# A change to a kernel

A Trainium2 kernel in raw Bass. Each change is traced through the code before it is run; then its result is given, and at the end why.

## The inputs

From the reference program:

~~~python
D_MODEL = 2048
BATCH = 1
SEQ = 256
DEPTH = 1
N_MIXERS = 3
D_FF = 4 * D_MODEL
D_PLE = 256
NORM_EPS = 1e-6
LN_EPS = 1e-5
NEG = -1e30
NSA_HEADS = 16
NSA_KV_HEADS = 4
NSA_HPG = NSA_HEADS // NSA_KV_HEADS
NSA_HEAD_DIM = D_MODEL // NSA_HEADS
NSA_CMP_LEN = 32
NSA_CMP_STRIDE = 16
NSA_CMP_HIDDEN = NSA_HEAD_DIM
NSA_SEL_LEN = 64
NSA_SEL_TOPK = 16
NSA_SEL_LOCAL = 2
NSA_WINDOW = 512
NSA_Q_BLOCK = 32
NSA_FORCE = 1e9
NSA_IN_WIDTH = NSA_HEADS * NSA_HEAD_DIM + 6 * NSA_KV_HEADS * NSA_HEAD_DIM + 3 * NSA_HEADS
CONV_WIDTH = 31
CONV_INNER = D_MODEL
GLA_HEADS = 4
GLA_DK = D_MODEL // 2 // GLA_HEADS
GLA_DV = D_MODEL // GLA_HEADS
GLA_GATE_RANK = 16
GLA_GATE_NORM = 16.0
GLA_CHUNK = 64
GLA_IN_WIDTH = 2 * GLA_HEADS * GLA_DK + 2 * GLA_HEADS * GLA_DV + GLA_GATE_RANK
N_MIXERS_2 = 4
HEAD_DIM = 64
N_HEADS = D_MODEL // HEAD_DIM
N_KV_HEADS = N_HEADS // 4
GQA_GROUP = N_HEADS // N_KV_HEADS
WINDOW = 128
Q_BLOCK = 128
DIFF_HEADS = D_MODEL // (2 * HEAD_DIM)
def setup_inputs(seed=0):
    out = dict(first_inputs(seed))
    for name, value in second_inputs(seed + 1).items():
        if name != "x":
            out[name + "_2"] = value
    return out
def setup_inputs(seed=0):
    import zlib
    import numpy as np
    out = dict(_drawn_inputs(seed))
    spreads = {}
    factors = {'norm_mix': 6.166,
     'norm_ffn': 9.225,
     'norm_ple': 200.0,
     'nsa_cmp_pos_k': 22.749,
     'nsa_cmp_pos_v': 35.265,
     'swa_sinks_2': 3.333,
     'p': 8.0,
     'ple_w_proj': 8.0,
     'ple_w_gate': 8.0}
    for name, (base, spread) in spreads.items():
        noise = np.random.default_rng([zlib.crc32(name.encode()), seed]).standard_normal(out[name].shape)
        drawn = base * np.exp(spread * noise) if base else spread * noise
        out[name] = __import__('jax').numpy.asarray(drawn.astype(out[name].dtype))
    for name, factor in factors.items():
        out[name] = (out[name] * factor).astype(out[name].dtype)
    return out
~~~

## The kernel

This version passes the check below. Parts that the changes do not touch are left out, as marked.

~~~python
from contextlib import ExitStack
import numpy as np
P = 128
S = 256
D = 2048
DT = D // P
QT = S // P
EPS = 1e-6
NEG = -1e30
HEADS, KVG, HPG = 16, 4, 4
CL, CS = 32, 16
NCMP = (S - CL) // CS + 1
NPAD = 32
NB = KVG * NCMP
D_FF = 8192
CH = 16
FF_CHUNKS = D_FF // P // CH
D_PLE = 256
SWA_HEADS, SWA_KV, HD = 32, 8, 64
WIN = 128
PAIRS = SWA_KV // 2
D_FF2 = 5632
FF2_T = D_FF2 // P
CHUNKS2 = [16, 16, 12]
NBUCK, MAXD = 32, 128
# ... lines 26 to 34 stand in the diff
BLK = 8
PW = BLK * P
STAGES = [("kv", 16, 16), ("q", 16, 16), ("cv", 4, 32), ("misc", 3, 2), ("vb", 2, 16), ("wo", 16, 16)]
for _c in range(FF_CHUNKS):
# ... lines 39 to 45 stand in the diff
NZ = {"gate": 0, "cv": 0, "vb": 0, "v2": 0, "misc": 1, "proj": 0, "wo2": 0, "dn0": 0, "dn1": 0, "dn2": 0}
_p = _u = _z = 0
for _name, _n, _k in STAGES:
    PB[_name], UB[_name], ZB[_name] = _p, _u, _z
# ... lines 50 to 56 stand in the diff
    _z += NZ.get(_name, _n)
NPIECE = _p
UB["end"] = _u
def columns(widths):
    at, out = 0, {}
# ... lines 62 to 64 left out
    return out, at
CO, NCONST = columns([("ident", P), ("mask", 2 * P), ("cmask", QT * CS), ("cvalid", QT * CS), ("sel", NB)])
# ... lines 67 to 73 stand in the diff
        js = range(g, min(g + 4, n))
        cuts = first if g // 4 < mixed else ((0, K),)
        out += [(j, k) for a, b in cuts for j in js for k in range(a, b or K)]
    return out
def ends(n, K, mixed=0, **first):
    at = {}
    for b, (j, k) in enumerate(order(n, K, mixed, **first)):
        if k == K - 1:
            at.setdefault(b // BLK, []).append(j)
    return at
# ... lines 84 to 90 left out
SWA_PIECES = 40
# ... lines 92 to 94 left out
class Steps:
    def __init__(self, eng, sem, base=0):
        self.eng, self.sem, self.n = eng, sem, base
    def __call__(self, ins):
# ... lines 99 to 105 stand in the diff
    ALU, ACT = mybir.AluOpType, mybir.ActivationFunctionType
    AX = mybir.AxisListType.X
    ds = bass.ds
    bias_rows = nc.dram_tensor("bias_rows", [SWA_HEADS, RB], F32)
    with ExitStack() as ctx:
        def sb(name, shape, dt=F32):
            return ctx.enter_context(nc.sbuf_tensor(name, shape, dt))
        def sem(name):
            return ctx.enter_context(nc.semaphore(name))
        raw = sb("raw", [P, SLOTS, PW])
        wboth = sb("wboth", [P, 2, SLOTS, PW], FR)
        whi, wlo = wboth[:, 0, :, :], wboth[:, 1, :, :]
        x = sb("x", [P, DT, S])
        A = sb("A", [P, DT, 2, S], FR)
# ... lines 120 to 125 left out
        Sm = sb("Sm", [P, 3 * 8 * P])
# ... lines 127 to 129 left out
        par = sb("par", [P, NPAR])
        ones = sb("ones", [P, P])
# ... lines 132 to 138 stand in the diff
        psum = [ctx.enter_context(nc.psum_tensor(f"bank{i}", [P, 512], F32)) for i in range(8)]
        bflat = bias[:, :, :, :].rearrange("p m a b -> p (m a b)")
# ... lines 141 to 143 left out
        zr, sq = ring(bflat, 0), ring(bflat, 4 * S, 8)
        tA, tB, tC = ring(Sm, 0), ring(Sm, 4 * S), ring(Sm, 8 * S)
        ub, c0 = ring(ptf, 0, 4, S + 4), ring(ptf, 4 * (S + 4), 2)
        sq2 = ring(ptf, 0)
        acc2, rs2 = tC[:, 0, :], tC[:, 1, :]
# ... lines 149 to 157 left out
        cprob = Sm[:, 0:512].rearrange("p (t h n) -> p t h n", t=QT, h=HEADS)
        cpad = Sm[:, 1024:2048].rearrange("p (t r g n) -> p t r g n", t=QT, r=HPG, g=KVG)
# ... lines 160 to 165 stand in the diff
        csum = zr[0:2 * NB, 0:2, 0:P]
        gT = zr[0:3 * HEADS, 2, :]
        sel = con[0:2 * NB, CO["sel"][0]:CO["sel"][1]]
        ident = con[:, CO["ident"][0]:CO["ident"][1]]
        mask = con[:, CO["mask"][0]:CO["mask"][1]]
        rs2b, rs3 = vN[:, QT, 0:S], vN[:, QT, S:2 * S]
# ... lines 172 to 174 left out
        def gain(name, t):
            return par[:, ds(PO[name][0] + t, 1)]
        def tile(buf, t):
            return buf[:, ds(t, 1), :].rearrange("p a b -> p (a b)")
# ... lines 179 to 181 left out
        hi_ready, lo_ready = sem("hi_ready"), sem("lo_ready")
        piece_used = sem("piece_used")
        z_ready = sem("z_ready")
# ... lines 185 to 191 left out
        acc_step = sem("acc_step")
        acc2_step = sem("acc2_step")
        acc_zero = sem("acc_zero")
        sum_ready, sum_step, var_ready, root_ready, rs_ready = (
            sem(n) for n in ("sum_ready", "sum_step", "var_ready", "root_ready", "rs_ready"))
        rs_turned, rcol_ready = sem("rs_turned"), sem("rcol_ready")
# ... lines 198 to 206 left out
        swa = {n: sem(f"swa_{n}") for n in (
            "scores", "max", "step", "shift", "sinkdiff", "exp", "sinkexp", "inverse", "scaled",
            "turned", "pt_act", "pt_dve", "o_done", "o_hi", "o_ready")}
        bias_in = [sem(f"bias_in{i}") for i in range(4)]
        wo_hi, wo_sq, a1_ready = sem("wo_hi"), sem("wo_sq"), sem("a1_ready")
        ff_relu, ff_hi, ff_step, ff_ready = sem("ff_relu"), sem("ff_hi"), sem("ff_step"), sem("ff_ready")
# ... lines 213 to 232 stand in the diff
            t, e0, e1 = BLOCKS[n % 3]
            return n // 3, t, e0, e1, Sm[:, n % 3 * 8 * P:(n % 3 + 1) * 8 * P].rearrange("p (e k) -> p e k", e=e1 - e0)
# ... lines 235 to 281 left out
        def _(pe):
# ... lines 283 to 333 left out
            def norm(name, bank=4, parts=(acc[:, :],)):
                pe.wait_ge(acc_step, ACC0[name] + NACC.get(name, DT))
                if acc2 in parts:
                    pe.wait_ge(acc2_step, ACC2[name])
# ... lines 338 to 347 stand in the diff
                    pe.wait_ge(z_ready, u + t + 1)
                for k in range(DT):
# ... lines 350 to 412 left out
            def project(st, it, **more):
                units(it * 8 + PB[st], PB[st], it * 4 + UB[st], UB[st], 4, DT, lambda j, k: A[:, k, :, :],
                      (lambda k: (a0_ready, k + 1)) if st == "kv" else None, **more)
            project("kv", 0, mixed=1, between={NORM_AT["kv"]: lambda: norm("kv")})
# ... lines 417 to 423 stand in the diff
                b, l0 = divmod(i * BLK, CL)
                piece = PB["cv"] + 2 * i
                pe.wait_ge(lo_ready, piece + 1)
# ... lines 427 to 522 left out
            def norms_k2():
                norm("k2")
# ... lines 525 to 531 stand in the diff
                nk = (t + 1) * P
                if n == 0:
                    pe.wait_ge(z_ready, 4 + UB["q2"])
# ... lines 535 to 567 left out
            def swa_after(i):
                for n in swa_due("out", i):
                    swa_output(n)
                for n in swa_due("turn", i):
                    swa_turn(n)
                for n in swa_due("score", i):
# ... lines 574 to 590 stand in the diff
                def hidden2(it, **more):
# ... lines 592 to 600 stand in the diff
                    s0 = PB[dn] + f * n // 2
# ... lines 602 to 604 left out
                    def rows_of(k, t):
                        s, w = (s0 + k // 2) % SLOTS, slice(k % 2 * WIDE, k % 2 * WIDE + WIDE)
                        tok = slice(t * P, t * P + P)
                        bank = psum[(u0 + t) % 4]
                        nc.tensor.matmul(bank[:, :], H[:, k, 0, tok], whi[:, s, w], start=(k == 0), stop=False)
                        nc.tensor.matmul(bank[:, :], H[:, k, 0, tok], wlo[:, s, w], start=False, stop=False)
                        return nc.tensor.matmul(bank[:, :], H[:, k, 1, tok], whi[:, s, w], start=False, stop=(k == n - 1))
                    final = n < CH and it * 2 + f == 3
                    for k in range(FIN_SPLIT if final else n):
                        pe.wait_ge(up_ready, t0 + k + 1)
                        if k % 2 == 0:
                            pe.wait_ge(lo_ready, p + (k // 2 + 1))
                        for t in range(QT):
# ... lines 618 to 625 stand in the diff
                                pe.wait_ge(lo_ready, p + (k // 2 + 1))
                            last = rows_of(k, 0)
                        last.then_inc(dn_half, 1)
                        for k in range(FIN_SPLIT, n):
# ... lines 630 to 645 stand in the diff
                            down2(it, f)
# ... lines 647 to 652 left out
        def _(dve):
            V = nc.vector
            dve.sem_inc(z_ready, 4)
            def split_lo(i, s):
# ... lines 657 to 664 stand in the diff
                        split_lo(p + q, (p0 + q) % SLOTS)
# ... lines 666 to 689 left out
            def rsqrt(dst, var, n):
                dve.wait_ge(root_ready, n)
                steps(V.reciprocal(dst, dst))
                steps(V.scalar_tensor_tensor(var, var, -0.5, dst, ALU.mult, ALU.mult))
                steps(V.tensor_tensor(var, var, dst, ALU.mult))
                return V.scalar_tensor_tensor(dst, var, 1.5, dst, ALU.add, ALU.mult)
            def norm(dst, n):
                dve.wait_ge(sum_ready, n)
                V.tensor_scalar(acc[:, :], psum[4][:, 0:S], 1.0 / D, EPS, ALU.mult, ALU.add).then_inc(var_ready, 1)
# ... lines 699 to 706 stand in the diff
                for t in range(QT):
                    V.tensor_scalar(vN[:, v0 + t, :], psum[(u + t) % 4][:, :], rcol[:, t:t + 1], None,
                                    ALU.mult).then_inc(z_ready, 1)
# ... lines 710 to 716 left out
            def norm_lo(dst, name, hi_sem, ready):
                def late(t, i):
                    dve.wait_ge(hi_sem, i + 1)
                    V.scalar_tensor_tensor(part(dst, t, 1), tile(x, t), gain(name, t) if name else gg[:, ds(t, 1)],
                                           part(dst, t, 0).bitcast(F32), ALU.mult, ALU.subtract).then_inc(ready, 1)
                return late
# ... lines 723 to 767 left out
            V.tensor_tensor(gg[:, :], par[:, PO["g_fin"][0]:PO["g_fin"][1]], par[:, PO["g0"][0]:PO["g0"][1]],
                            ALU.mult).then_inc(gg_ready, 1)
# ... lines 770 to 929 left out
                return V.tensor_tensor(zr[:, j % 4, :], psum[(UB["gate"] + j) % 4][:, 0:S], rs[:, :], ALU.mult)
# ... lines 931 to 933 left out
            def norms_k2():
# ... lines 935 to 941 left out
                dve.wait_ge(rs_ready, 5)
                V.tensor_scalar(rs2b, rs[:, :], float(HD) ** -0.5, None, ALU.mult).then_inc(rs_ready, 1)
# ... lines 944 to 951 stand in the diff
                c = slice(8 * t + e0, 8 * t + e1)
# ... lines 953 to 976 left out
            def swa_lo(n):
                g, t, _, _, _ = swa_block(n)
# ... lines 979 to 987 stand in the diff
                    swa_copy(n)
# ... lines 989 to 996 left out
                if i < 32 and i % 2:
                    j = i // 2
                    dve.wait_ge(piece_used, p + SLOTS + i + 1)
# ... lines 1000 to 1030 stand in the diff
                V.scalar_tensor_tensor(tA[:, slot, :], ub[:, slot, 1:S + 1], w[1], c0[:, slot % 2, :], ALU.mult,
                                       ALU.add).then_inc(up_step, 1)
# ... lines 1033 to 1035 left out
            t0 = 0
            for c, n in enumerate(CHUNKS2):
# ... lines 1038 to 1053 stand in the diff
                    for t in range(QT):
                        dst = yN[:, t, ds((it * 2 + f) * WIDE, WIDE)]
                        bank = psum[(UB[dn] + 2 * f + t) % 4][:, :]
# ... lines 1057 to 1073 left out
                else:
                    for it in range(2):
                        down2(it, AHEAD * it)
# ... lines 1077 to 1083 stand in the diff
                if t == 0:
                    dve.wait_ge(dn_half, 1)
# ... lines 1086 to 1088 left out
                dve.wait_ge(z_ready, 4 + UB["end"] - 1 + t)
                V.tensor_tensor(lastg[:, t, :], yN[:, t, w], g3row[:, w], ALU.mult).then_inc(dn_scaled, 1)
# ... lines 1091 to 1098 stand in the diff
                for f in range(4):
                    w = slice(f * WIDE, f * WIDE + WIDE)
# ... lines 1101 to 1103 left out
        def _(act):
            C = nc.scalar
            def warm(function):
                C.activation(scratch[:, :], ones[:, 0:1], function)
            def split_hi(i, s, lap):
                act.wait_ge(raw_landed[s], lap)
                act.wait_ge(piece_used, i + 1)
                C.copy(whi[:, s, :], raw[:, s, :]).then_inc(hi_ready, 1)
# ... lines 1112 to 1119 stand in the diff
                        split(p, p0, q, count, it)
                    if q - LEAD - 1 in between:
                        between[q - LEAD - 1]()
                    for step, behind in ((late, lag), (each, 1)):
                        if step:
                            for j in at.get(q - LEAD - behind - hold, []):
                                if hold == 0 or j < 4:
                                    step(j)
                            for j in at.get(q - LEAD - behind, []):
                                if hold and j >= 4:
                                    step(j)
# ... lines 1131 to 1168 left out
            def root(n, dst, var=acc[:, :]):
                act.wait_ge(var_ready, n)
                C.activation(dst, var, ACT.Sqrt).then_inc(root_ready, 1)
# ... lines 1172 to 1266 left out
                C.activation(sq2[:, j % 4, :], tile(x, j), ACT.Square, scale=gain("g_fin", j)).then_inc(ple_sq, 1)
# ... lines 1268 to 1294 left out
            def swa_copy(n):
                act.wait_ge(swa["turned"], 2 * n + 1)
                C.copy(swa_turned_to(n, 0), psum[6][:, :].rearrange("p (e q) -> p e q", e=4)).then_inc(swa["pt_act"], 1)
            def swa_hi(n):
# ... lines 1299 to 1308 stand in the diff
                    split(PB["q2"], PB["q2"], i + LEAD, 0, 0)
                for n in swa_due("copy", i):
                    swa_copy(n)
                for n in swa_due("hi", i):
# ... lines 1313 to 1334 stand in the diff
                def tap(j):
                    act.wait_ge(z_used, 4 + ZB[up] + j + 1)
                    C.activation(c0[:, j % 2, :], ub[:, j % 4, 0:S], ACT.Copy,
                                 scale=par[:, ds(PO["conv"][0] + 3 * (2 * t0 + j), 1)]).then_inc(up_c0, 1)
                def tail(j):
                    if j % 2 == 0:
                        act.wait_ge(up_conv, 2 * t0 + j + 1)
                        C.activation(tC[:, j % 4, :], tB[:, j % 4, :], ACT.Sigmoid).then_inc(up_sig, 1)
                    else:
# ... lines 1344 to 1380 stand in the diff
            G = nc.gpsimd
            pool.sem_inc(z_used, 4)
            G.memset(ones[:, :], 1.0).then_inc(ones_set, 1)
            def add_acc(dst, src, n):
                pool.wait_ge(acc_step, n)
                G.tensor_tensor(dst, dst, src, ALU.add).then_inc(acc_step, 1)
# ... lines 1387 to 1468 left out
            for i in range(SWA_PIECES):
                if i < 32 and i % 2:
# ... lines 1471 to 1497 stand in the diff
                def preact(j):
# ... lines 1499 to 1527 left out
def tiled(w, mixed=0, **first):
    k, n = w.shape
    tiles = w.reshape(k // P, P, n // P, P).transpose(2, 0, 1, 3)
    return ordered(tiles, mixed, **first)
def ordered(tiles, mixed, **first):
    unit, kt = zip(*order(*tiles.shape[:2], mixed, **first))
    return tiles[list(unit), list(kt)]
def kernel(**inp):
# ... lines 1536 to 1544 left out
    def rows(w):
        k, n = w.shape
        return w.reshape(k // P, P, n // WIDE, 4, P).transpose(2, 0, 3, 1, 4).reshape(-1, P, P)
# ... lines 1548 to 1551 left out
    stream = [tiled(kc, 1), tiled(vc), tiled(ks), tiled(kw), tiled(w_in[:, :D]),  in_turn,
              misc.reshape(P, BLK, P).transpose(1, 0, 2), rows(vw), tiled(a["nsa_w_out"][0], 1)]
# ... lines 1554 to 1559 left out
    swa = a["swa_w_in_2"][0]
# ... lines 1561 to 1572 stand in the diff
    q = np.arange(P)
    causal = np.where(q[None, :] <= q[:, None], 0, NEG)
    tok = np.arange(S).reshape(QT, P, 1)
    n = np.arange(CS)
    valid = (n * CS + CL - 1 <= tok) & (n < NCMP)
    consts = np.concatenate([np.eye(P), np.zeros((P, P)), causal, np.where(valid, 0, NEG).transpose(1, 0, 2).reshape(P, -1),
# ... lines 1579 to 1586 left out
    setup = np.concatenate([onehot, band, a["rel_bias_table_2"]], axis=1)
# ... lines 1588 to 1590 left out
    g2 = a["norm_g_2"][0]
    params = np.concatenate([col(a["norm_mix"][0]), col(a["norm_ffn"][0]), col(a["norm_ple"][0]), col(a["norm_final"]),
                             col(g2[0]), col(g2[1]), col(g2[2]), col(g2[3]), conv, a["nsa_cmp_pos_k"][0].T,
                             a["nsa_cmp_pos_v"][0].T, np.broadcast_to(sinks, (P, SWA_HEADS))], axis=1)
# ... lines 1595 to 1601 stand in the diff
    F32 = mybir.dt.float32
# ... lines 1603 to 1607 left out
~~~

## The check

Each version is built for the chip and then run in the instruction-level simulator with its race detector on. The run must end, and the outputs must be finite and agree with the reference within bounds. A version can fail by a data race, a semaphore race, a deadlock, NaN or inf, wrong values, a read of memory that it has not written, or a refusal by the build. The simulator fills memory that was never written with NaN and refuses most reads of bytes that still belong to an earlier tile.

## Change 1, to the kernel above

~~~diff
--- before.py
+++ after.py
@@ -26,9 +26,9 @@
 RB = 384
 FIRST_SPLITS = [1, 3, 6, 9, 13, 17]
 FIRST_LAG = 6
-POST_SPLITS = [8, 11, 14, 17]
 WIDE = 4 * P
 FIN_SPLIT = 4
+POST_SPLIT = 8
 SLOTS = 4
 LEAD = 3
 AHEAD = LEAD + 2
@@ -39,7 +39,7 @@
     if _c == FF_CHUNKS - 1:
         STAGES += [("proj", 16, 2)]
     STAGES += [(f"ff{_c}", CH, 16), (f"fd{_c}", 16, CH)]
-STAGES += [("gate", 16, 16), ("k2", 4, 16), ("v2", 2, 16), ("q2", 16, 16), ("wo2", 16, 16)]
+STAGES += [("gate", 16, 16), ("k2", 4, 16), ("v2", 2, 16), ("q2", 16, 16), ("wo2", 8, 16)]
 for _c, _n in enumerate(CHUNKS2):
     STAGES += [(f"up{_c}", 2 * _n, 16), (f"dn{_c}", 8, _n)]
 PB, UB, ZB = {}, {}, {}
@@ -50,7 +50,7 @@
     _blocks = _n * _k
     if _name in ("vb", "v2"):
         _blocks = _n // 2 * 4 * 16
-    if _name[:2] == "dn":
+    if _name[:2] == "dn" or _name == "wo2":
         _blocks = 16 * _k
     _p += 1 if _name == "misc" else _blocks // BLK
     _u += _n
@@ -67,7 +67,7 @@
 SO, NSETUP = columns([("onehot", RB), ("band", RB), ("table", SWA_HEADS)])
 PO, NPAR = columns([("g_mix", DT), ("g_ffn", DT), ("g_ple", DT), ("g_fin", DT), ("g0", DT), ("g1", DT), ("g2", DT),
                     ("g3", DT), ("conv", 3 * 2 * FF2_T), ("pos_k", CL), ("pos_v", CL), ("sink", SWA_HEADS)])
-LATE_LAST = ((0, 12), (12, DT))
+BY_TILE = tuple((k, k + 1) for k in range(12)) + ((12, DT),)
 def order(n, K, mixed=0, first=((0, 4), (4, 8), (8, None))):
     out = []
     for g in range(0, n, 4):
@@ -99,7 +99,7 @@
         self.n = self.n + 1
         ins.then_inc(self.sem, 1)
         self.eng.wait_ge(self.sem, self.n)
-def program(nc, xT, pT, wstream, consts, setup, params, grow, out):
+def program(nc, xT, pT, wstream, consts, setup, params, grows, out):
     import concourse.bass as bass
     from concourse import mybir
     F32, FR = mybir.dt.float32, mybir.dt.float32r
@@ -132,7 +132,7 @@
         scratch = sb("scratch", [P, 1])
         acc = sb("acc", [P, S])
         rs = sb("rs", [P, S])
-        rcol = sb("rcol", [P, QT])
+        rcol = sb("rcol", [P, 2 * QT])
         gg = sb("gg", [P, DT])
         gts = sb("gts", [P, QT, 3 * HEADS])
         small = sb("small", [P, 6, 16])
@@ -160,6 +160,9 @@
         yN = y[:, :, :].rearrange("p a b -> p (a b)").rearrange("p (t d) -> p t d", t=QT)
         xN = [kT[:, :, :, :].rearrange("p b g t -> p (b g t)"), vN[:, :, :].rearrange("p t d -> p (t d)")]
         g3row = bflat[:, 4 * S:4 * S + D]
+        gfrow, g1row = bflat[:, 0:D], Sm[:, 0:D]
+        junk = Sm[:, D:D + QT * WIDE].rearrange("p (t c) -> p t c", t=QT)
+        xssq, xvar, xrs = small[:, 3, 0:8].rearrange("p (t f) -> p t f", t=QT), small[:, 4, 0:QT], small[:, 5, 0:QT]
         lastg = Sm[:, 0:QT * WIDE].rearrange("p (t c) -> p t c", t=QT)
         ssq, fvar, frs = small[:, 0, 0:8].rearrange("p (t f) -> p t f", t=QT), small[:, 1, 0:QT], small[:, 2, 0:QT]
         mx, nmx, sums, esk, tot, coef = (small[:, i, :] for i in range(6))
@@ -213,20 +216,21 @@
         fd_hi, fd_sq, a2_ready = sem("fd_hi"), sem("fd_sq"), sem("a2_ready")
         ple_sig, ple_step, ple_x, ple_hi, ple_sq, a3_ready = (
             sem(n) for n in ("ple_sig", "ple_step", "ple_x", "ple_hi", "ple_sq", "a3_ready"))
-        xn_ready = sem("xn_ready")
-        wo2_sq = sem("wo2_sq")
-        post_t, post_x, post_hi, post_sq, a4_ready = (sem(n) for n in ("post_t", "post_x", "post_hi", "post_sq", "a4_ready"))
+        in_gf, in_g1 = sem("in_gf"), sem("in_g1")
+        wo2_half, wo2_sq, post_step, post_rs = (sem(n) for n in ("wo2_half", "wo2_sq", "post_step", "post_rs"))
+        post_x, post_turned, post_hi, post_sq, a4_ready = (sem(n) for n in ("post_x", "post_turned", "post_hi", "post_sq", "a4_ready"))
+        diag_ready = sem("diag_ready")
         up_c0, up_step, up_conv, up_sig, up_gated, up_h, up_hi, up_ready = (
             sem(n) for n in ("up_c0", "up_step", "up_conv", "up_sig", "up_gated", "up_h", "up_hi", "up_ready"))
         dn_sq, dn_scaled, x_turned, x_copied, in_g3 = (sem(n) for n in ("dn_sq", "dn_scaled", "x_turned", "x_copied", "in_g3"))
         dn_pooled = sem("dn_pooled")
         fin_step, fin_rs, fin_out, out_done = (sem(n) for n in ("fin_step", "fin_rs", "fin_out", "out_done"))
         dn_half = sem("dn_half")
-        NORMS = ["kv", "ff0", "gate", "k2", "post", "up0"]
-        NACC = {"up0": DT // 2}
+        NORMS = ["kv", "ff0", "gate", "k2"]
+        NACC = {}
         ACC0 = {n: sum(NACC.get(m, DT) for m in NORMS[:i]) for i, n in enumerate(NORMS)}
-        ACC2 = {"k2": DT + 1, "up0": DT + DT // 2 + 1}
-        NORM_AT = {"kv": 6, "ff0": 1, "gate": 3, "k2": 3, "up0": 7}
+        ACC2 = {"k2": DT + 1}
+        NORM_AT = {"kv": 6, "ff0": 1, "gate": 3, "k2": 3, "up0": 6}
         BLOCKS = [(0, 0, 8), (1, 0, 4), (1, 4, 8)]
         NBLOCK = 3 * KVG
         def att_block(n):
@@ -338,10 +342,10 @@
                 for i, src in enumerate(parts):
                     last = nc.tensor.matmul(psum[bank][:, 0:S], ones[:, :], src, start=(i == 0), stop=(i == len(parts) - 1))
                 last.then_inc(sum_ready, 1)
-            def turn_rs(i):
+            def turn_rs(i, *rows):
                 pe.wait_ge(rs_ready, i)
-                for t in range(QT):
-                    last = nc.tensor.transpose(psum[6][:, t * P:t * P + P], rs[:, t * P:t * P + P], ident)
+                for t in range(QT * len(rows)):
+                    last = nc.tensor.transpose(psum[6][:, t * P:t * P + P], rows[t // QT][:, t % QT * P:t % QT * P + P], ident)
                 last.then_inc(rs_turned, 1)
             def natural(p, u, src, between={}, pitch=1):
                 for t in range(QT):
@@ -417,7 +421,7 @@
             with pe.Fori(1, 4) as it:
                 project("kv", it)
             pe.wait_ge(in_k, 16)
-            turn_rs(1)
+            turn_rs(1, rs)
             with pe.Fori(0, 4) as it:
                 project("q", it)
             def compress(i):
@@ -525,7 +529,7 @@
                 norm("k2", 5, (acc2,))
             units(PB["k2"], PB["k2"], UB["k2"], UB["k2"], 4, DT, lambda j, k: H[:, k, :, :], lambda k: (a3_ready, k + 1),
                   between={NORM_AT["k2"]: norms_k2}, mixed=1)
-            turn_rs(5)
+            turn_rs(5, rs, rs3)
             natural(PB["v2"], UB["v2"], H)
             def swa_scores(n):
                 g, t, e0, e1, _ = swa_block(n)
@@ -574,17 +578,70 @@
                     swa_scores(n)
             units(PB["q2"], PB["q2"], UB["q2"], UB["q2"], 16, DT, lambda j, k: H[:, k, :, :], banks=2,
                   between={q: lambda q=q: swa_after(q) for q in range(32)})
-            def out2(it, **more):
-                units(it * 8 + PB["wo2"], PB["wo2"], it * 4 + UB["wo2"], UB["wo2"], 4, DT, lambda j, k: A[:, k, :, :],
-                      lambda k: (swa["o_ready"], k // HPG * 2 + 2), **more)
-            def out2_bank(j):
-                pe.wait_ge(z_ready, 4 + UB["wo2"] + min(j - 1, 0))
-                if j >= 2:
+            def turn_x(i):
+                if i >= 4:
+                    pe.wait_ge(x_copied, i - 3)
+                for d in range(4):
+                    last = nc.tensor.transpose(psum[4 + i % 4][:, d * P:d * P + P], x[:, i // QT * 4 + d, i % QT * P:i % QT * P + P], ident)
+                last.then_inc(x_turned, 1)
+            def out2(f):
+                p = PB["wo2"] + 8 * f
+                def rows_of(k, t):
+                    s, w = (p + k // 2) % SLOTS, slice(k % 2 * WIDE, k % 2 * WIDE + WIDE)
+                    tok = slice(t * P, t * P + P)
+                    bank = psum[(UB["wo2"] + 2 * f + t) % 4]
+                    nc.tensor.matmul(bank[:, :], A[:, k, 0, tok], whi[:, s, w], start=(k == 0), stop=False)
+                    nc.tensor.matmul(bank[:, :], A[:, k, 0, tok], wlo[:, s, w], start=False, stop=False)
+                    return nc.tensor.matmul(bank[:, :], A[:, k, 1, tok], whi[:, s, w], start=False, stop=(k == DT - 1))
+                if f == 0:
+                    pe.wait_ge(z_ready, 4 + UB["wo2"])
+                elif f == 1:
                     pe.wait_ge(swa["shift"], NBLOCK)
-            out2(0, mixed=1, first=LATE_LAST, free=out2_bank, between={q: lambda q=q: swa_after(32 + q) for q in range(6)})
-            with pe.Fori(1, 4) as it:
-                out2(it)
-            norm("post")
+                else:
+                    pe.wait_ge(z_ready, UB["wo2"] + 2 * f + QT)
+                for k in range(POST_SPLIT if f == 3 else DT):
+                    if f == 0:
+                        pe.wait_ge(swa["o_ready"], k // HPG * 2 + 2)
+                    if k % 2 == 0:
+                        pe.wait_ge(lo_ready, p + k // 2 + 1)
+                    for t in range(QT):
+                        last = rows_of(k, t)
+                    if k % 2 == 1:
+                        last.then_inc(piece_used, 1)
+                        if f == 0:
+                            swa_after(32 + k // 2)
+                        elif f < 3 and 2 <= k // 2 < 6:
+                            turn_x(4 * (f - 1) + k // 2 - 2)
+                if f == 3:
+                    for k in range(POST_SPLIT, DT):
+                        if k % 2 == 0:
+                            pe.wait_ge(lo_ready, p + k // 2 + 1)
+                        last = rows_of(k, 0)
+                    last.then_inc(wo2_half, 1)
+                    for k in range(POST_SPLIT, DT):
+                        last = rows_of(k, 1)
+                        if k % 2 == 1:
+                            last.then_inc(piece_used, 1)
+            for f in range(4):
+                out2(f)
+            def turn_post(q, t):
+                if q >= 4:
+                    pe.wait_ge(a4_ready, 2 * (q - 4) + 2)
+                pe.wait_ge(post_x, 4 * t + q // 2 + 1)
+                for d in (2 * q, 2 * q + 1):
+                    last = nc.tensor.transpose(psum[4 + q % 4][:, d % 2 * S + t * P:d % 2 * S + t * P + P], xN[t][:, d * P:d * P + P], ident)
+                if t == 1:
+                    last.then_inc(post_turned, 1)
+            def late_tiles(q):
+                for t in range(QT):
+                    turn_post(q, t)
+            def spread_rs():
+                pe.wait_ge(diag_ready, 1)
+                nc.tensor.matmul(psum[4][:, 0:S], ones[:, :], acc[:, :], start=True, stop=True).then_inc(sum_ready, 1)
+            pe.wait_ge(x_copied, 8)
+            for t in range(QT):
+                for q in range(4):
+                    turn_post(q, t)
             t0 = 0
             for c, n in enumerate(CHUNKS2):
                 up, dn = f"up{c}", f"dn{c}"
@@ -592,9 +649,9 @@
                     units(it * 8 + PB[up], PB[up], it * 4 + UB[up], UB[up], 4, DT, lambda j, k: A[:, k, :, :],
                           lambda k: (a4_ready, k + 1), **more)
                 if c == 0:
-                    hidden2(0, mixed=1, between={NORM_AT["up0"]: lambda: norm("up0", parts=(acc[:, :], acc2))})
-                    hidden2(1, mixed=1)
-                with pe.Fori(2 if c == 0 else 0, n // 2) as it:
+                    late = {q - 3: lambda q=q: late_tiles(q) for q in range(4, 8)}
+                    hidden2(0, mixed=1, first=BY_TILE, between={**late, NORM_AT["up0"]: spread_rs})
+                with pe.Fori(1 if c == 0 else 0, n // 2) as it:
                     hidden2(it)
                 def down2(it, f):
                     p = it * n + f * n // 2 + PB[dn]
@@ -618,8 +675,6 @@
                             last = rows_of(k, t)
                         if k % 2 == 1:
                             last.then_inc(piece_used, 1)
-                            if n < CH:
-                                turn_x(it * 2 + f, k // 2)
                     if final:
                         for k in range(FIN_SPLIT, n):
                             if k % 2 == 0:
@@ -630,16 +685,6 @@
                             last = rows_of(k, 1)
                             if k % 2 == 1:
                                 last.then_inc(piece_used, 1)
-                def turn_x(f, q):
-                    i = 4 * f + q - 2
-                    if f > 1 or q < 2 or i >= 2 * QT * 2:
-                        return
-                    if i >= 4:
-                        pe.wait_ge(x_copied, i - 3)
-                    t, c = i % QT, i // QT
-                    for d in range(4):
-                        last = nc.tensor.transpose(psum[4 + i % 4][:, d * P:d * P + P], x[:, 4 * c + d, t * P:t * P + P], ident)
-                    last.then_inc(x_turned, 1)
                 if n == CH:
                     with pe.Fori(0, 2) as it:
                         for f in range(2):
@@ -657,8 +702,8 @@
                 dve.wait_ge(hi_ready, i + 1)
                 V.tensor_tensor(wlo[:, s, :], raw[:, s, :], whi[:, s, :].bitcast(F32), ALU.subtract).then_inc(lo_ready, 1)
             def body(p, p0, u, u0, zu, z0, n, K, late=None, lag=1, skip=0, short=0, between={}, dst=None, direct=None, add=False,
-                     hold=0, mixed=0):
-                at = ends(n, K, mixed)
+                     hold=0, mixed=0, **first):
+                at = ends(n, K, mixed, **first)
                 count = n * K // BLK
                 for q in range(LEAD, count + max(AHEAD, LEAD + lag)):
                     if AHEAD + skip <= q < count + AHEAD - short:
@@ -699,8 +744,9 @@
                 dve.wait_ge(var_ready, n)
                 return rsqrt(dst, acc[:, :], n)
             def columns_of_rs(n):
+                k = n * QT
                 dve.wait_ge(rs_turned, n)
-                V.tensor_copy(rcol[:, :], psum[6][:, 0:QT * P].rearrange("p (t c) -> p t c", t=QT)[:, :, 0]).then_inc(rcol_ready, 1)
+                V.tensor_copy(rcol[:, 0:k], psum[6][:, 0:k * P].rearrange("p (t c) -> p t c", t=k)[:, :, 0]).then_inc(rcol_ready, 1)
                 dve.wait_ge(rcol_ready, n)
             def take_values(pieces, u, v0):
                 dve.wait_ge(piece_used, SLOTS + pieces)
@@ -944,8 +990,6 @@
             body(PB["k2"], PB["k2"], UB["k2"], UB["k2"], ZB["k2"], ZB["k2"], 4, DT, mixed=1, between={NORM_AT["k2"]: norms_k2})
             columns_of_rs(2)
             values(PB["v2"], UB["v2"], 0)
-            def normed(t):
-                V.scalar_tensor_tensor(tile(x, t), tile(x, t), gain("g_fin", t), rs3, ALU.mult, ALU.mult).then_inc(xn_ready, 1)
             st = Steps(dve, swa["step"])
             def swa_maxima(n):
                 g, t, e0, e1, probs = swa_block(n)
@@ -979,9 +1023,17 @@
                 dve.wait_ge(swa["o_hi"], 2 * g + 2 - t)
                 V.tensor_tensor(swa_out(A, n, 1), psum[4 + t][:, :].rearrange("p (r q) -> p r q", r=HPG),
                                 swa_out(A, n, 0).bitcast(F32), ALU.subtract).then_inc(swa["o_ready"], 1)
-            def out2_in(j, it=0):
-                V.tensor_reduce(tile(y, it * 4 + j), psum[(UB["wo2"] + j) % 4][:, :].rearrange("p (h c) -> p c h", h=2), AX,
-                                ALU.add).then_inc(z_ready, 1)
+            def out2_in(t, f):
+                dve.wait_ge(in_g1, 16)
+                dve.wait_ge(wo2_sq, 2 * f + t + 1)
+                w = slice(f * WIDE, f * WIDE + WIDE)
+                V.tensor_tensor(yN[:, t, w], psum[(UB["wo2"] + 2 * f + t) % 4][:, :], g1row[:, w], ALU.mult).then_inc(z_ready, 1)
+            def x_in(i):
+                t, w = i % QT, slice(i // QT * WIDE, i // QT * WIDE + WIDE)
+                dve.wait_ge(in_gf, 16)
+                dve.wait_ge(x_turned, i + 1)
+                V.scalar_tensor_tensor(xN[t][:, w], psum[4 + i % 4][:, :], rcol[:, QT + t:QT + t + 1], gfrow[:, w], ALU.mult,
+                                       ALU.mult).then_inc(x_copied, 1)
             p = PB["q2"]
             for i in range(SWA_PIECES + 2):
                 for n in swa_due("copy", i):
@@ -1000,31 +1052,64 @@
                     dve.wait_ge(z_used, ZB["q2"] + j + 1)
                     V.tensor_reduce(z[:, (ZB["q2"] + j) % 4, :], psum[(UB["q2"] + j % 2) % 4][:, :].rearrange("p (h c) -> p c h", h=2),
                                     AX, ALU.add).then_inc(z_ready, 1)
-                for j in ends(4, DT, 1, first=LATE_LAST).get(i - 32, []):
-                    dve.wait_ge(piece_used, p + SLOTS + i + 1)
-                    out2_in(j)
-                if i >= SWA_PIECES:
-                    normed(2 * (i - SWA_PIECES))
-                    normed(2 * (i - SWA_PIECES) + 1)
-            def out2(it, **more):
-                body(it * 8 + PB["wo2"], PB["wo2"], it * 4 + UB["wo2"], UB["wo2"], it * 4 + ZB["wo2"], ZB["wo2"], 4, DT,
-                     lambda j: normed(it * 4 + j), dst=lambda j: tile(y, it * 4 + j), **more)
-            with dve.Fori(1, 3) as it:
-                out2(it)
-            out2(3, short=1)
-            norm(rs[:, :], 6).then_inc(rs_ready, 1)
-            dve.wait_ge(rs_ready, 7)
-            dve.wait_ge(xn_ready, DT)
-            lo4 = norm_lo(A, "g2", post_hi, a4_ready)
-            for t in range(DT + 5):
-                if t < DT:
-                    V.scalar_tensor_tensor(tA[:, t % 4, :], y[:, t, :], gain("g1", t), rs[:, :], ALU.mult,
-                                           ALU.mult).then_inc(post_t, 1)
-                if 3 <= t < DT + 3:
-                    lo4(t - 3, t - 3)
-                if t - 3 in POST_SPLITS:
-                    i = 4 + POST_SPLITS.index(t - 3)
-                    split_lo(PB["up0"] + i, (PB["up0"] + i) % SLOTS)
+                if i == SWA_PIECES:
+                    for t in range(QT):
+                        out2_in(t, 0)
+            p = PB["wo2"] + 8
+            for i in range(21):
+                if i >= 2:
+                    split_lo(p + i + LEAD, (p + i + LEAD) % SLOTS)
+                if 3 <= i < 7:
+                    x_in(i - 3)
+                if 11 <= i < 15:
+                    x_in(i - 7)
+                if i in (8, 16):
+                    for t in range(QT):
+                        out2_in(t, i // 8)
+            st = Steps(dve, post_step)
+            def post_scale(t):
+                c = slice(t, t + 1)
+                dve.wait_ge(wo2_sq, 7 + t)
+                st(V.tensor_reduce(fvar[:, c], ssq[:, t, :], AX, ALU.add))
+                V.tensor_scalar(fvar[:, c], fvar[:, c], 1.0 / D, EPS, ALU.mult, ALU.add).then_inc(var_ready, 1)
+                out2_in(t, 3)
+                dve.wait_ge(var_ready, 6 + t)
+                rsqrt(frs[:, c], fvar[:, c], 6 + t).then_inc(post_rs, 1)
+                dve.wait_ge(post_rs, t + 1)
+                dve.wait_ge(z_ready, 4 + UB["wo2"] + 7 + t)
+            def post_add(t, f):
+                w = slice(f * WIDE, f * WIDE + WIDE)
+                V.scalar_tensor_tensor(xN[t][:, w], yN[:, t, w], frs[:, t:t + 1], xN[t][:, w], ALU.mult, ALU.add).then_inc(post_x, 1)
+            def post_lo(d):
+                dve.wait_ge(post_hi, d + 1)
+                V.scalar_tensor_tensor(A[:, d, 1, :], psum[4 + d // 2 % 4][:, d % 2 * S:d % 2 * S + S], gain("g2", d),
+                                       A[:, d, 0, :].bitcast(F32), ALU.mult, ALU.subtract).then_inc(a4_ready, 1)
+            def split_next(q):
+                split_lo(PB["up0"] + q, (PB["up0"] + q) % SLOTS)
+            dve.wait_ge(x_copied, 8)
+            post_scale(0)
+            split_next(0)
+            for f in range(4):
+                post_add(0, f)
+            post_scale(1)
+            for q in range(8):
+                if q < 4:
+                    post_add(1, q)
+                split_next(q + 1)
+                for d in (2 * q, 2 * q + 1):
+                    post_lo(d)
+            def post_norm():
+                dve.wait_ge(post_sq, 8)
+                st(V.tensor_reduce(xvar, xssq, AX, ALU.add))
+                V.tensor_scalar(xvar, xvar, 1.0 / D, EPS, ALU.mult, ALU.add).then_inc(var_ready, 1)
+                dve.wait_ge(var_ready, 8)
+                st(rsqrt(xrs, xvar, 8))
+                for t in range(QT):
+                    last = V.tensor_scalar(acc[:, t * P:t * P + P], ident, xrs[:, t:t + 1], None, ALU.mult)
+                last.then_inc(diag_ready, 1)
+            def take_rs():
+                dve.wait_ge(sum_ready, 6)
+                V.tensor_copy(rs[:, :], psum[4][:, 0:S]).then_inc(rs_ready, 1)
             def conv(i, slot):
                 dve.wait_ge(up_c0, i + 1)
                 w = [par[:, ds(i * 3 + (PO["conv"][0] + k), 1)] for k in range(3)]
@@ -1038,16 +1123,8 @@
                 up, dn = f"up{c}", f"dn{c}"
                 def hidden2(**more):
                     body(PB[up], PB[up], UB[up], UB[up], ZB[up], ZB[up], 2 * n, DT, lambda j: conv(2 * t0 + j, j % 4), **more)
-                def sum_half():
-                    dve.wait_ge(post_sq, DT // 2 + 1)
-                    V.tensor_copy(acc2, y[:, DT // 2, :]).then_inc(acc2_step, 1)
-                    for t in range(DT // 2 + 1, DT):
-                        dve.wait_ge(post_sq, t + 1)
-                        dve.wait_ge(acc2_step, t + DT // 2 + 1)
-                        V.tensor_tensor(acc2, acc2, y[:, t, :], ALU.add).then_inc(acc2_step, 1)
                 if c == 0:
-                    hidden2(mixed=2, skip=len(POST_SPLITS) + 4 - AHEAD, hold=4,
-                            between={5: sum_half, NORM_AT["up0"]: lambda: norm(rs[:, :], 7).then_inc(rs_ready, 1)})
+                    hidden2(mixed=1, first=BY_TILE, skip=9 - AHEAD, between={0: post_norm, NORM_AT["up0"] - 1: take_rs})
                 else:
                     hidden2()
                 def down2_in(it, f):
@@ -1077,7 +1154,6 @@
                 t0 += n
             st = Steps(dve, fin_step)
             dve.wait_ge(in_g3, 16)
-            dve.wait_ge(x_copied, 8)
             for t in range(QT):
                 c = slice(t, t + 1)
                 w = slice(3 * WIDE, 4 * WIDE)
@@ -1091,8 +1167,8 @@
                 dve.wait_ge(dn_sq, 7 + t)
                 st(V.tensor_reduce(fvar[:, c], ssq[:, t, :], AX, ALU.add))
                 V.tensor_scalar(fvar[:, c], fvar[:, c], 1.0 / D, EPS, ALU.mult, ALU.add).then_inc(var_ready, 1)
-                dve.wait_ge(var_ready, 8 + t)
-                rsqrt(frs[:, c], fvar[:, c], 8 + t).then_inc(fin_rs, 1)
+                dve.wait_ge(var_ready, 9 + t)
+                rsqrt(frs[:, c], fvar[:, c], 9 + t).then_inc(fin_rs, 1)
                 dve.wait_ge(fin_rs, t + 1)
                 dve.wait_ge(dn_scaled, t + 1)
                 dve.wait_ge(dn_pooled, 6)
@@ -1112,8 +1188,8 @@
             def split(p, p0, i, per, it):
                 q = p0 + i
                 split_hi(p + i, q % SLOTS, (it * (per // SLOTS) + (q // SLOTS + 1)) * 16)
-            def body(p, p0, it, n, K, each=None, late=None, skip=0, short=0, between={}, hold=0, mixed=0, lag=2):
-                at = ends(n, K, mixed)
+            def body(p, p0, it, n, K, each=None, late=None, skip=0, short=0, between={}, hold=0, mixed=0, lag=2, **first):
+                at = ends(n, K, mixed, **first)
                 count = n * K // BLK
                 for q in range(LEAD, count + max(AHEAD, LEAD + lag)):
                     if AHEAD + skip <= q < count + AHEAD - short:
@@ -1299,10 +1375,23 @@
                 g, t, _, _, _ = swa_block(n)
                 act.wait_ge(swa["o_done"], 2 * g + 2 - t)
                 C.copy(swa_out(A, n, 0), psum[4 + t][:, :].rearrange("p (r q) -> p r q", r=HPG)).then_inc(swa["o_hi"], 1)
-            def square(i, j):
-                act.wait_ge(z_ready, i + (4 + UB["wo2"] + 1))
-                act.wait_ge(acc_step, i + (ACC0["post"] - 3))
-                C.activation(sq[:, j, :], tile(y, i), ACT.Square).then_inc(wo2_sq, 1)
+            def square(t, f):
+                if t == 0 and f == 3:
+                    act.wait_ge(wo2_half, 1)
+                else:
+                    act.wait_ge(piece_used, SLOTS + PB["wo2"] + 8 * f + 8)
+                if f:
+                    act.wait_ge(wo2_sq, 2 * f + t - 1)
+                C.activation(junk[:, t, :], psum[(UB["wo2"] + 2 * f + t) % 4][:, :], ACT.Square, accum_out=ssq[:, t, f:f + 1]).then_inc(wo2_sq, 1)
+            def square_x(t, f):
+                act.wait_ge(post_x, 4 * t + f + 1)
+                i = 4 * t + f
+                if i >= 2:
+                    act.wait_ge(post_sq, i - 1)
+                C.activation(junk[:, i % 2, :], xN[t][:, f * WIDE:f * WIDE + WIDE], ACT.Square, accum_out=xssq[:, t, f:f + 1]).then_inc(post_sq, 1)
+            def post_hi_of(d):
+                act.wait_ge(post_turned, d // 2 + 1)
+                C.activation(A[:, d, 0, :], psum[4 + d // 2 % 4][:, d % 2 * S:d % 2 * S + S], ACT.Copy, scale=gain("g2", d)).then_inc(post_hi, 1)
             warm(ACT.Exp)
             for i in range(SWA_PIECES + 2):
                 if i + LEAD >= AHEAD:
@@ -1313,22 +1402,37 @@
                     swa_hi(n)
                 for n in swa_due("exp", i):
                     swa_exp(n)
-                for j in ends(4, DT, 1, first=LATE_LAST).get(i - 33, []):
-                    square(j, j)
-            def out2(it, **more):
-                body(it * 8 + PB["wo2"], PB["wo2"], it, 4, DT, lambda j: square(it * 4 + j, j), **more)
-            with act.Fori(1, 3) as it:
-                out2(it)
-            out2(3, short=1)
-            root(6, rs[:, :])
-            for t in range(DT + 8):
-                if t < DT:
-                    act.wait_ge(post_x, t + 1)
-                    C.activation(A[:, t, 0, :], x[:, t, :], ACT.Copy, scale=gain("g2", t)).then_inc(post_hi, 1)
-                if t in POST_SPLITS:
-                    split(PB["up0"], PB["up0"], 4 + POST_SPLITS.index(t), 0, 0)
-                if t >= 8:
-                    C.activation(y[:, t - 8, :], x[:, t - 8, :], ACT.Square).then_inc(post_sq, 1)
+                if i == 38:
+                    act.wait_ge(swa["turned"], 2 * NBLOCK)
+                    act.dma_start(g1row, grows[1].partition_broadcast(P)).then_inc(in_g1, 16)
+                    act.dma_start(gfrow, grows[0].partition_broadcast(P)).then_inc(in_gf, 16)
+                if i == SWA_PIECES:
+                    for t in range(QT):
+                        square(t, 0)
+            p = PB["wo2"] + 8
+            for i in range(21):
+                if i >= 2:
+                    split(p, p, i + LEAD, 0, 0)
+                if i in (8, 16):
+                    for t in range(QT):
+                        square(t, i // 8)
+            warm(ACT.Sqrt)
+            p = PB["up0"]
+            square(0, 3)
+            root(6, frs[:, 0:1], fvar[:, 0:1])
+            for q in range(2):
+                split(p, p, q, 0, 0)
+            square(1, 3)
+            root(7, frs[:, 1:2], fvar[:, 1:2])
+            for f in range(2):
+                square_x(0, f)
+            for q in range(8):
+                for d in (2 * q, 2 * q + 1):
+                    post_hi_of(d)
+                if q < 7:
+                    split(p, p, q + 2, 0, 0)
+                if 1 <= q < 7:
+                    square_x((q + 1) // 4, (q + 1) % 4)
             t0 = 0
             for c, n in enumerate(CHUNKS2):
                 up, dn = f"up{c}", f"dn{c}"
@@ -1344,37 +1448,30 @@
                         act.wait_ge(up_h, t0 + j // 2 + 1)
                         C.copy(part(H, j // 2, 0), zr[:, j % 4, :]).then_inc(up_hi, 1)
                 if c == 0:
-                    body(PB[up], PB[up], 0, 2 * n, DT, tap, tail, mixed=2, skip=len(POST_SPLITS) + 4 - AHEAD, hold=4,
-                         between={NORM_AT["up0"]: lambda: root(7, rs[:, :])})
+                    body(PB[up], PB[up], 0, 2 * n, DT, tap, tail, mixed=1, first=BY_TILE, skip=9 - AHEAD,
+                         between={0: lambda: root(8, xrs, xvar)})
                 else:
                     body(PB[up], PB[up], 0, 2 * n, DT, tap, tail)
                 if n == CH:
                     with act.Fori(0, 2) as it:
                         body(it * n + PB[dn], PB[dn], it, 8, n)
                 else:
-                    def copy_x(i):
-                        act.wait_ge(x_turned, i + 1)
-                        C.copy(xN[i % QT][:, i // QT * WIDE:i // QT * WIDE + WIDE], psum[4 + i % 4][:, :]).then_inc(x_copied, 1)
                     def square3(t, f):
                         act.wait_ge(z_ready, 4 + UB[dn] + 2 * f + t + 1)
                         C.activation(zr[:, 2 * t:2 * t + 2, :].rearrange("p a b -> p (a b)"), yN[:, t, f * WIDE:f * WIDE + WIDE], ACT.Square,
                                      accum_out=ssq[:, t, f:f + 1]).then_inc(dn_sq, 1)
-                    act.dma_start(g3row, grow.partition_broadcast(P)).then_inc(in_g3, 16)
+                    act.dma_start(g3row, grows[2].partition_broadcast(P)).then_inc(in_g3, 16)
                     for q in range(2 * n):
                         if 2 <= q and q + LEAD < 2 * n:
                             split(PB[dn], PB[dn], q + LEAD, 0, 0)
                         f, h = divmod(q, n // 2)
-                        if f < 2 and h > 2:
-                            copy_x(4 * f + h - 3)
-                        if f in (1, 2) and h == 0:
-                            copy_x(4 * f - 1)
                         if f and f < 4 and h == 0:
                             for t in range(QT):
                                 square3(t, f - 1)
                     warm(ACT.Sqrt)
                     for t in range(QT):
                         square3(t, 3)
-                        root(8 + t, frs[:, t:t + 1], fvar[:, t:t + 1])
+                        root(9 + t, frs[:, t:t + 1], fvar[:, t:t + 1])
                 t0 += n
         @block.gpsimd
         def _(pool):
@@ -1471,27 +1568,10 @@
                     take(UB["q2"], ZB["q2"], i // 2, mul(y[:, i // 2, :], rs2b))
                 for n in swa_due("inv", i):
                     swa_scale(n)
-            G.memset(acc[:, :], 0.0).then_inc(acc_zero, 1)
+            pool.wait_ge(swa["o_ready"], 2 * PAIRS)
+            G.memset(ub[:, :, 0:2], 0.0).then_inc(acc_zero, 1)
             pool.wait_ge(acc_zero, 5)
-            with pool.Fori(0, 4) as it:
-                for j in range(4):
-                    pool.wait_ge(wo2_sq, it * 4 + (j + 1))
-                    add_acc(acc[:, :], sq[:, j, :], it * 4 + (ACC0["post"] + j))
-            with pool.Fori(0, 4) as it:
-                for j in range(4):
-                    t = it * 4 + j
-                    pool.wait_ge(post_t, t + 1)
-                    G.tensor_tensor(tile(x, t), tile(x, t), tA[:, j, :], ALU.add).then_inc(post_x, 1)
-            G.memset(acc[:, :], 0.0).then_inc(acc_zero, 1)
-            pool.wait_ge(acc_zero, 6)
-            with pool.Fori(0, 2) as it:
-                for j in range(4):
-                    pool.wait_ge(post_sq, it * 4 + (j + 1))
-                    add_acc(acc[:, :], tile(y, it * 4 + j), it * 4 + (ACC0["up0"] + j))
-            G.memset(ub[:, :, 0:2], 0.0).then_inc(acc_zero, 1)
-            pool.wait_ge(rs_ready, 8)
-            G.memset(acc[:, :], 0.0).then_inc(acc_zero, 1)
-            pool.wait_ge(acc_zero, 8)
+            pool.wait_ge(rs_ready, 7)
             t0 = 0
             for c, n in enumerate(CHUNKS2):
                 up, dn = f"up{c}", f"dn{c}"
@@ -1561,12 +1641,12 @@
     kv2 = SWA_KV * HD
     heads = np.arange(SWA_HEADS * HD).reshape(PAIRS, 2, HPG, HD).transpose(0, 2, 1, 3).reshape(-1)
     sinks = a["swa_sinks_2"][0].reshape(PAIRS, 2, HPG).transpose(0, 2, 1).reshape(-1)
-    stream += [tiled(swa[:, D:D + kv2], 1), rows(swa[:, D + kv2:]), tiled(swa[:, :D][:, heads]), tiled(a["swa_w_out_2"][0][heads], 1, first=LATE_LAST)]
+    stream += [tiled(swa[:, D:D + kv2], 1), rows(swa[:, D + kv2:]), tiled(swa[:, :D][:, heads]), rows(a["swa_w_out_2"][0][heads])]
     up, down = a["ffn_w_up_2"][0], a["ffn_w_down_2"][0]
     both = up.reshape(DT, P, 2, FF2_T, P).transpose(3, 2, 0, 1, 4)
     t0 = 0
     for n in CHUNKS2:
-        stream += [ordered(both[t0:t0 + n].reshape(2 * n, DT, P, P), 2 if t0 == 0 else 0), rows(down[t0 * P:(t0 + n) * P])]
+        stream += [ordered(both[t0:t0 + n].reshape(2 * n, DT, P, P), 1 if t0 == 0 else 0, first=BY_TILE), rows(down[t0 * P:(t0 + n) * P])]
         t0 += n
     wstream = np.concatenate(stream).reshape(NPIECE, BLK, P, P).transpose(0, 2, 1, 3)
     wstream = np.ascontiguousarray(wstream).reshape(NPIECE, P, PW)
@@ -1595,7 +1675,7 @@
     arrays = {
         "xT": a["x"][0].T.reshape(DT, P, S).transpose(1, 0, 2),
         "pT": a["p"][0, 0].T.reshape(2, P, S).transpose(1, 0, 2),
-        "wstream": wstream, "consts": consts, "setup": setup, "params": params, "grow": a["norm_g_2"][0][3],
+        "wstream": wstream, "consts": consts, "setup": setup, "params": params, "grows": np.stack([a["norm_final"], a["norm_g_2"][0][1], a["norm_g_2"][0][3]]),
     }
     arrays = {k: np.ascontiguousarray(v) for k, v in arrays.items()}
     nc = bacc.Bacc("TRN2", target_bir_lowering=False, num_devices=1)
~~~

### Trace

1. Hunks in diff order.
- Constants: `POST_SPLIT = 8`; `wo2` becomes 8 units with `16 * _k` blocks; `LATE_LAST` gives way to `BY_TILE`.
- Setup: `rcol` doubles; new views `gfrow`, `g1row`, `junk`, `xssq`, `xvar`, `xrs`; new semaphores; `NORMS` loses post and up0.
- PE: `turn_rs` turns two rows; new `turn_x`, `out2`, `turn_post`, `spread_rs`; `turn_x` leaves down2.
- DVE: `out2_in`, `x_in`, `post_scale`, `post_add`, `post_lo`, `post_norm`, `take_rs`.
- ACT: `square`, `square_x`, `post_hi_of`, two row DMAs; `copy_x` removed.
- Pool: acc sums and memsets removed; the ub memset remains.
- Host: wo2 as `rows`, up0 by tile, `grows`.

2. Are unit numbers and banks still aligned? UB runs kv 0, q 16, cv 32, misc 36, vb 39, wo 41, then 57; four ff/fd pairs and proj give 201, gate 217, k2 221, v2 223, q2 239. So UB["wo2"] = 239, which is 3 mod 4. f=0 uses banks 3 and 0, f=1 uses 1 and 2. q2 (223, `banks=2`) used 3 and 0, and f=0 waits for z_ready 4+239. f=1 waits for `swa["shift"]`, as the removed `j >= 2` did. f=2 waits for UB+6, the first two evictions; f=3 waits for UB+8, four. Each eviction waits for its square, so both readers are finished. up0 starts at 247, again 3 mod 4.

3. Does f=0 meet its attention outputs? k=12 waits for o_ready 8 at relative piece 38, after `swa_after(32..37)`. The removed order needed k=4..11 already in piece 32, so the new demand is later. Pieces: 16*16/8 = 32, as before.

4. Splits of wo2. The q2 loops end at i=41, splitting q2 piece 44, which is wo2 piece 12, relative 4 for `PB["wo2"] + 8`. The next loop starts at i=2 with 5 and ends at i=20 with 23, the last piece. At i=8 the square needs relative pieces 0..7 used; all are split. x_in(4) at i=11 needs PE at relative piece 10, split at i=7. No cycle.

5. Row loads. `g1row` is Sm[0:2048], `gfrow` is bflat[0:2048]. Could probabilities or bias still be in use? ACT waits for `swa["turned"], 2 * NBLOCK` = 24, after all transposes, hence after exp and bias reads. Could that wait block the turns? Only if a turn needs ACT work due after i=38; the due table is left out, but step 3 needs the last output issued by 37, hence its turn too. The DVE waits for in_g1 and in_gf.

6. xN under kT and vN. x_in(0) overwrites keys after x_turned 1, which follows all PE scores and outputs in PE order. x_in(5), at i=12, overwrites rs2b and rs3. rs3 was turned by `turn_rs(5, rs, rs3)` into psum[6] columns 256..511 and taken by `columns_of_rs(2)` with k=4; rs2b served only q2. `turn_x` banks 4..7: PE has passed o_ready 8; i>=4 waits for x_copied i-3.

7. Post scaling counts. var_ready stood at 5; post_scale makes 6 and 7, post_norm 8, the final pair 9 and 10, matching root 6, 7, 8, 9+t. wo2_sq reaches 7 with square(0,3) after wo2_half, while PE writes the other bank for t=1. z_ready waits 4+239+7 and +8 match the seventh and eighth out2_in. post_rs is waited for before frs is read. junk[1] from square(1,3) is followed by square_x(0,1): root(7) lies between, and var_ready 7 follows the DVE's wait for wo2_sq 8, so it is ordered.

8. Transposes of the new x. post_x is 1..4 for t=0, 5..8 for t=1; turn_post(q,t) waits for 4t+q//2+1. q=0: 1 and 5; q=7: 4 and 8. Banks 4..7 are reused at q=4 after a4_ready 2, both tiles of q=0. Columns d%2*256+t*128 fill one bank.

9. Deadlock through slots? up0 piece b below 6 holds k=2b,2b+1; pieces 6 and 7 hold k=12..15. ACT at q=3 splits piece 5, needing piece 1 used, that is a4_ready 4, supplied by DVE q=1. ACT q=6 splits 8, needing piece 4 used and a4_ready 10, supplied at DVE q=4. late_tiles(4..7) sit at 1..4, before pieces 4..7 need them. Both engines presplit 0..8 and resume at `AHEAD + skip` = 9. Closed.

10. The norm. post_norm runs at body q=4 after post_sq 8. acc becomes ident times xrs, ones times acc broadcasts per token, in psum[4]; diag_ready follows all post_lo reads. sum_ready 5 becomes 6 and take_rs waits for 6. It runs at DVE q=9, ahead of the first eviction, also at q=9; PE reaches key 6 with lo pieces through 9 available.

11. Is any PSUM bank touched by two engines at once? ACT `post_hi_of(2q+1)` waits only for post_turned, while DVE `post_lo(2q)` waits for post_hi 2q+1. Both read bank 4+q%4, different columns, and nothing orders them. The Trainium skill's PSUM page counts two reads on one bank and quadrant as a collision on silicon. The check is the simulator; two reads change no bytes, and the printed lines do not show whether its detector counts them. This stays open.

12. Values. xN = x * rs3 * norm_final plus y*g1*rs; A = g2 times that, hi and lo; up0 scaled by rs. The final sum reads xN, kept since x_in; tA, tB, tC, zr and ub lie in Sm, bflat and ptf. tC over junk follows up_conv, which follows post_sq 8. The host orders wo2 by `rows` and up0 by BY_TILE, as PE does.

13. Weighing: counts, slots and orders close. The riskiest access is the DVE's overwrite of keys and values by xN, closed by `dve.wait_ge(x_turned, i + 1)`. What remains is the read-read bank overlap of step 11, which would be B if the detector counts it. The forecast is a pass, with that reserve.

Verdict before the run: it passes the check (chance of passing: 70 in 100).

### Result

The version failed with a data race.

~~~text
PsumBankConflict: PSUM bank conflict (core 0): DVE READ(bank4) and the earlier Activation READ(bank4) both use PSUM bank 4, partitions 0-31, and nothing orders them: the earlier instruction is Activation instruction #1011 and engine DVE is only synchronized with Activation instructions through #1010.
Prior Instruction I-13301 : ACT Activation wait:S[post_turned]>=1 out=[dt.float32r@A_set+512:[[8192, 128], [1, 256]]] in=[dt.float32@bank4_set+256:[[512, 128], [1, 256]], 0, dt.float32@par_set+97:[[488, 128], [1, 1]], 0] func=ActivationFunctionType.Copy  update:S[post_hi]++1
Current Instruction I-9797 : DVE TensorScalarPtr wait:S[post_hi]>=1 out=[dt.float32r@A_set+256:[[8192, 128], [1, 256]]] in=[dt.float32@bank4_set:[[512, 128], [1, 256]], dt.float32@par_set+96:[[488, 128], [1, 1]], dt.float32@A_set:[[8192, 128], [1, 256]]] op0=AluOpType.mult reverse0=False op1=AluOpType.subtract reverse1=False apply_transpose=False is_tensor_scalar_addr=False is_scalar_tensor_tensor=True is_tensor_tensor_scan=False negate_second_output=False  update:S[a4_ready]++1
~~~

## Trying a fix

Step 11 found this. ACT I-13301 is `post_hi_of(1)`, reading bank4 from column 256; DVE I-9797 is `post_lo(0)`, which waits only for post_hi 1. A repair can place both ACT reads of a bank before either DVE read; the DVE wait supplies that.

~~~diff
--- before.py
+++ after.py
@@ -1082,5 +1082,5 @@
                 V.scalar_tensor_tensor(xN[t][:, w], yN[:, t, w], frs[:, t:t + 1], xN[t][:, w], ALU.mult, ALU.add).then_inc(post_x, 1)
             def post_lo(d):
-                dve.wait_ge(post_hi, d + 1)
+                dve.wait_ge(post_hi, d // 2 * 2 + 2)
                 V.scalar_tensor_tensor(A[:, d, 1, :], psum[4 + d // 2 % 4][:, d % 2 * S:d % 2 * S + S], gain("g2", d),
                                        A[:, d, 0, :].bitcast(F32), ALU.mult, ALU.subtract).then_inc(a4_ready, 1)
~~~

The wait becomes 2q+2 for both tiles of bank 4+q%4, so both Activation reads finish first; the next write there waits for a4_ready, hence for both engines. Deadlock is not expected: `post_hi_of(2q+1)` needs only the post_turned count that `post_hi_of(2q)` already met, and no split stands between them. Waits and counts after this point were not reached by the failed run, notably the up0 norm and the final sum; they remain the main risk. Chance of passing: 82 in 100.

The patched version passed the check.

The run confirms that the new wait clears the conflict and that later counts hold; the patched version was not run on a chip. It cures the fault and gives up the overlap of `post_lo(2q)` with `post_hi_of(2q+1)`. The forecast's "the next write there waits for a4_ready" holds for q=0..3; after q=4, bank 4 is next written by `spread_rs`, which waits for `diag_ready`.

## Why change 1 failed

Bank and 32-partition quadrant decide, not address, and reads against reads count too: the Trainium skill's PSUM page says so. Before the change, the post path's ACT copy read `x[:, t, :]` in SBUF, so no bank was shared there.

A run on a chip would be harmed whenever the reads overlap. The page measured ScalarE-read with VectorE-read, disjoint columns included, as `PSUM_COLLISION`, with mostly wrong data. This kernel on a chip: not run.

The trace in hindsight. Step 11 found the exact pair, then set it aside: "two reads change no bytes, and the printed lines do not show whether its detector counts them". Step 13 forecast a pass over it. The first half misleads: colliding readers mostly get wrong data, by the page that the step cites, so two reads can change what is written to `A`. The second half made an unseen detector decide a case that the chip rule had already settled: the step had the bank, both engines, the missing wait and the rule.

The kernel showed the contrast. `swa_hi` and `swa_lo` share one bank per output block, with the DVE behind `swa["o_hi"]`. New in the post path was packing two tiles into one bank that ACT and the DVE each read tile by tile; `turn_x` had already packed four transposes into a bank, but one instruction read them all. The patched version takes the order that `swa_lo` has, for a pair of tiles at a time.

The unit numbers, the z_ready thresholds, the var_ready sequence and the piece order in steps 2, 7 and 9 hold. Step 3 has a slip: under `LATE_LAST` the eight blocks of piece 32 are k=0..7 of the first unit, and k=8..11 come in piece 33, so piece 32 did not need k=4..11. Its conclusion that the new demand is later still holds.

To carry over. When a change packs two tiles into one PSUM bank and ACT and the DVE each read them in turn, check that the DVE's wait for the first tile also covers ACT's access to the second. The same holds for any two of TensorE, ScalarE and VectorE in one bank and one 32-partition quadrant: either may go first, but something must order them. Disjoint columns and read-only use do not excuse the overlap; different quadrants or different banks do.
